# A change to a kernel

A Trainium2 kernel in Tile. Each change is traced through the code before it is run; then its result is given, and at the end why.

## The inputs

From the reference program:

~~~python
D_MODEL = 1024
BATCH = 1
SEQ = 512
DEPTH = 1
POOL_WINDOWS = (2, 4, 8, 16)
POOL_GROUPS = 4
POOL_W = D_MODEL // 2
POOL_GC = POOL_W // POOL_GROUPS
HEAD_DIM = 64
B_HEADS = 8
B_W = B_HEADS * HEAD_DIM
IDX_HEADS = 8
IDX_DIM = 32
DSA_TOPK = 256
C_HEADS = 8
C_KV_GROUPS = 2
C_W = C_HEADS * HEAD_DIM
KVW = C_KV_GROUPS * HEAD_DIM
CMP_LEN = 32
CMP_STRIDE = 16
SLC_LEN = 64
SLC_N = 16
WIN = 512
FORCE_BONUS = 1e4
N_BRANCH = 3
QBLK = 128
LN_EPS = 1e-5
NEG = -1e30
ALPHA = (2 * DEPTH) ** 0.25
BETA = (8 * DEPTH) ** -0.25
IN_WIDTHS = (POOL_W, POOL_W,
             B_W, HEAD_DIM, HEAD_DIM, B_W,
             IDX_HEADS * IDX_DIM, IDX_DIM, IDX_HEADS,
             C_W, KVW, KVW, KVW, KVW, KVW, KVW,
             C_HEADS * 3, C_W,
             N_BRANCH * D_MODEL)
N_IN = sum(IN_WIDTHS)
kernel_name = "hybrid_pool_dsa_nsa_deepnorm"
_drawn_inputs = setup_inputs
def setup_inputs(seed: int = 0) -> dict:
    key = jax.random.key(seed)
    ks = jax.random.split(key, 19)
    nrm = lambda k, shape, s: jax.random.normal(k, shape, jnp.float32) * s
    L, D = DEPTH, D_MODEL
    return {
        "x": nrm(ks[0], (BATCH, SEQ, D), 1.0),
        "w_in": nrm(ks[1], (L, D, N_IN), D ** -0.5),
        "b_in": nrm(ks[2], (L, N_IN), 0.02),
        "pool_w": nrm(ks[3], (L, POOL_GROUPS, POOL_GC, POOL_GC), POOL_GC ** -0.5),
        "pool_b": nrm(ks[4], (L, POOL_GROUPS, POOL_GC), 0.02),
        "pool_scale": 1.0 + nrm(ks[5], (L, POOL_W), 0.02),
        "cmp_pos_k": nrm(ks[6], (L, CMP_LEN, HEAD_DIM), 0.1),
        "cmp_pos_v": nrm(ks[7], (L, CMP_LEN, HEAD_DIM), 0.1),
        "cmp_w1_k": nrm(ks[8], (L, CMP_LEN * HEAD_DIM, HEAD_DIM), (CMP_LEN * HEAD_DIM) ** -0.5),
        "cmp_w2_k": nrm(ks[9], (L, HEAD_DIM, HEAD_DIM), HEAD_DIM ** -0.5),
        "cmp_w1_v": nrm(ks[10], (L, CMP_LEN * HEAD_DIM, HEAD_DIM), (CMP_LEN * HEAD_DIM) ** -0.5),
        "cmp_w2_v": nrm(ks[11], (L, HEAD_DIM, HEAD_DIM), HEAD_DIM ** -0.5),
        "w_proj_a": nrm(ks[12], (L, POOL_W, D), POOL_W ** -0.5 * BETA),
        "w_proj_b": nrm(ks[13], (L, B_W, D), B_W ** -0.5 * BETA),
        "w_proj_c": nrm(ks[14], (L, C_W, D), C_W ** -0.5 * BETA),
        "w_o": nrm(ks[15], (L, D, D), D ** -0.5 * BETA),
        "ln_g": 1.0 + nrm(ks[16], (L, D), 0.02),
        "ln_b": nrm(ks[17], (L, D), 0.02),
    }
def setup_inputs(seed=0):
    import zlib
    import numpy as np
    out = dict(_drawn_inputs(seed))
    spreads = {}
    factors = {'b_in': 8.0,
     'pool_b': 8.0,
     'pool_scale': 8.0,
     'cmp_pos_k': 8.0,
     'cmp_pos_v': 8.0,
     'cmp_w1_k': 8.0,
     'cmp_w2_k': 8.0,
     'cmp_w1_v': 4.354,
     'cmp_w2_v': 4.023,
     'w_proj_b': 3.043,
     'w_proj_c': 2.923,
     'ln_g': 2.86,
     'ln_b': 2.874}
    for name, (base, spread) in spreads.items():
        noise = np.random.default_rng([zlib.crc32(name.encode()), seed]).standard_normal(out[name].shape)
        drawn = base * np.exp(spread * noise) if base else spread * noise
        out[name] = __import__('jax').numpy.asarray(drawn.astype(out[name].dtype))
    for name, factor in factors.items():
        out[name] = (out[name] * factor).astype(out[name].dtype)
    return out
~~~

## The kernel

This version passes the check below.

~~~python
from contextlib import ExitStack
import concourse.bass as bass
import concourse.tile as tile
from concourse import mybir
from concourse._compat import with_exitstack
F32 = mybir.dt.float32
F32R = mybir.dt.float32r
BF = mybir.dt.bfloat16
F16 = mybir.dt.float16
AF = mybir.ActivationFunctionType
OP = mybir.AluOpType
AX = mybir.AxisListType
PSUM = bass.MemoryType.PSUM
S = 512
D = 1024
NT = S // 128
KT = D // 128
NEG = -1e30
MARK = -3e38
PSC = 2.0 ** 14
ALPHA = 2.0 ** 0.25
NV = 352
I_IQ, I_KK, I_CQ, I_KC, I_VC, I_CZ, I_BQ, I_BZ, I_AX, I_AZ, I_G = (
    1, 3, 5, 9, 10, 11, 15, 19, 23, 27, 31)
NTILES = I_G + 24
EARLY = (0, I_KK)
@with_exitstack
def trunk(ctx, tc, a, out, dbg=None):
    nc = tc.nc
    dbg = dbg or (lambda *_: None)
    cp = ctx.enter_context(tc.tile_pool(name="cp", bufs=1))
    bp = ctx.enter_context(tc.tile_pool(name="bp", bufs=1))
    sp = ctx.enter_context(tc.tile_pool(name="sp", bufs=2))
    pd = ctx.enter_context(tc.tile_pool(name="pd", bufs=2, space=PSUM))
    pm = ctx.enter_context(tc.tile_pool(name="pm", bufs=1, space=PSUM))
    pq = ctx.enter_context(tc.tile_pool(name="pq", bufs=3, space=PSUM))
    pv = ctx.enter_context(tc.tile_pool(name="pv", bufs=2, space=PSUM))
    BUFS = {"x": 8, "wst": 2, "wh": 2, "wl": 2, "s": 3, "p": 2, "pt": 2, "t": 19, "b": 6}
    def big(tag, name, dt=F32, shape=(128, 2, 512)):
        return bp.tile(list(shape), dt, tag=tag, name=name, bufs=BUFS[tag])
    def sm(name, n=8, bufs=4):
        return sp.tile([128, n], F32, tag=name, name=name, bufs=bufs)
    def dps(name):
        return pd.tile([128, 512], F32, tag="pd", name=name)
    def qps(name):
        return pq.tile([128, 512], F32, tag="pq", name=name)
    def mps(name):
        return pm.tile([128, 512], F32, tag="pm", name=name)
    def f(ap):
        return ap.bitcast(F32)
    def split(h, l, src):
        nc.scalar.activation(h, src, AF.Copy)
        nc.vector.tensor_sub(l, src, f(h))
    def mm3(ps, wh, wl, rh, rl, start, stop):
        nc.tensor.matmul(ps, wh, rh, start=start, stop=False)
        nc.tensor.matmul(ps, wh, rl, start=False, stop=False)
        nc.tensor.matmul(ps, wl, rh, start=False, stop=stop)
    def const(name):
        t = cp.tile(list(a[name].shape), F32, name=name)
        nc.sync.dma_start(t, a[name])
        return t
    POOL = [False]
    def load_w(src, n, tag="w"):
        st = big("wst", f"{tag}_st", F32, (128, 1024))
        h = big("wh", f"{tag}_h", F32R, (128, 1024))
        l = big("wl", f"{tag}_l", F32R, (128, 1024))
        with tc.high_priority():
            nc.sync.dma_start(st[:, :n], src)
            nc.scalar.activation(h[:, :n], st[:, :n], AF.Copy)
            eng = nc.gpsimd if POOL[0] else nc.vector
            eng.tensor_sub(l[:, :n], st[:, :n], f(h[:, :n]))
        return h, l
    xh = [big("x", f"xh{i}", F32R) for i in range(4)]
    xl = [big("x", f"xl{i}", F32R) for i in range(4)]
    early = {}
    xst = [big("pt", f"xst{i}", F32, (128, 4, 512)) for i in range(2)]
    def load_x(k):
        st = xst[k // 4][:, k % 4]
        dma = nc.sync.dma_start(st, a["xT"][:, k, :])
        split(xh[k // 2][:, k % 2, :], xl[k // 2][:, k % 2, :], st)
        return dma
    def load_early(i, c, n):
        if i not in early:
            early[i] = [big(t, f"w{i}{c}", d, (128, 1024)) for t, c, d in (
                ("s", "s", F32), ("t", "h", F32R), ("t", "l", F32R))]
        s = slice(c * 1024 // n, (c + 1) * 1024 // n)
        st, h, l = early[i]
        nc.sync.dma_start(st[:, s], a["wt"][i][:, s])
        split(h[:, s], l[:, s], st[:, s])
    bias = const("bias")
    with tc.high_priority():
        for k in "a01b23c4d567":
            if k in "abcd":
                load_early(EARLY["abcd".index(k) % 2], "abcd".index(k) // 2, 2)
            else:
                dma = load_x(int(k))
    ctx.enter_context(tc.issue_after(dma.ins))
    def X(part, k, s0=0, s1=S):
        return (xh, xl)[part][k // 2][:, k % 2, s0:s1]
    bhalf = cp.tile([128, NTILES], F32, name="bhalf")
    nc.vector.tensor_scalar(bhalf, bias, 0.5, None, op0=OP.mult)
    def dense(i, m=128, s0=0, ps=None):
        wh, wl = early[i][1:] if i in early else load_w(a["wt"][i], 1024, f"w{i}")
        ps = (ps or dps)(f"d{i}")
        n = S - s0
        for k in range(KT):
            w = slice(k * 128, k * 128 + m)
            mm3(ps[:m, :n], wh[:, w], wl[:, w], X(0, k, s0), X(1, k, s0), k == 0, k == KT - 1)
            yield
        return ps[:, :n], bias[:, i:i + 1]
    def hi(dst, src, b):
        nc.scalar.activation(dst, src, AF.Identity, bias=b)
    def lo(dst, src, b, h):
        nc.vector.scalar_tensor_tensor(dst, src, b, f(h), op0=OP.add, op1=OP.subtract)
    LOW, UPP = slice(0, 64), slice(64, 128)
    def keystack(name, ps, b, r):
        o = LOW if r == UPP else UPP
        kk = big("t", name, F32R)
        hi(kk[r, 0], ps[r], b[r])
        lo(kk[r, 1], ps[r], b[r], kk[r, 0])
        nc.gpsimd.tensor_copy(kk[o], f(kk[r]))
        return kk
    def keypair(g):
        ps, b = yield from dense(I_KK + g, ps=dps if g else qps)
        return [keystack(f"kk{g}{i}", ps, b, (LOW, UPP)[i]) for i in range(2)]
    def queries(i, name):
        ps, b = yield from dense(i)
        q = big("t", name, F32R)
        for hh, r, o in ((0, LOW, UPP), (1, UPP, LOW)):
            hi(q[r, hh], ps[r], b[r])
            lo(q[o, hh], ps[r], b[r], q[r, hh])
        return q
    VH = cp.tile([128, NT, 320], F16, name="vh")
    VL = cp.tile([128, NT, 320], F16, name="vl")
    IW = cp.tile([128, NT, 8], F32, name="iw")
    GS = cp.tile([128, NT, 24], F32, name="gs")
    vscale = cp.tile([128, 1], F32, name="vscale")
    yscale = cp.tile([128, 1], F32, name="yscale")
    ident = cp.tile([128, 128], F32, name="ident")
    def values():
        nc.sync.dma_start(ident, a["ident"])
        bve = big("b", "bve", F32, (128, NV))
        nc.sync.dma_start(bve, bass.AP(tensor=a["bve"].tensor, offset=a["bve"].offset, ap=[[0, 128], [1, NV]]))
        wv = []
        for c in range(4):
            st = big("ppss"[c], f"wvst{c}", F32, (128, 2, NV))
            h = big("t", f"wvh{c}", F32R, (128, 2, NV))
            l = big("t", f"wvl{c}", F32R, (128, 2, NV))
            with tc.high_priority():
                nc.sync.dma_start(st, a["wve"][:, 2 * c:2 * c + 2, :])
                split(h, l, st)
            wv.append((h, l))
        vv = [big("s", f"v32{i}", F32, (128, 2, NV)) for i in range(2)]
        mx = sm("vmx", NT, 1)
        for ts in ((0, 1, 2), (3,)):
            ps = {t: qps(f"ve{t}")[:, :NV] for t in ts}
            for k in range(KT):
                for t in ts:
                    mm3(ps[t], X(0, k, t * 128, t * 128 + 128), X(1, k, t * 128, t * 128 + 128),
                        wv[k // 2][0][:, k % 2, :], wv[k // 2][1][:, k % 2, :], k == 0, k == KT - 1)
                    yield
            for t in ts:
                v = vv[t // 2][:, t % 2]
                nc.vector.tensor_add(v, ps[t], bve)
                nc.vector.tensor_reduce(mx[:, t:t + 1], v[:, :320], AX.X, OP.max, apply_absolute_value=True)
            for t in ts:
                v = vv[t // 2][:, t % 2]
                nc.vector.tensor_scalar(IW[:, t], v[:, 320:328], 8 ** -0.5 * 32 ** -0.5, None, op0=OP.mult)
                nc.scalar.activation(GS[:, t], v[:, 328:352], AF.Tanh, scale=0.5)
        nc.vector.tensor_scalar(GS, GS, 1.0, PSC * 0.5, op0=OP.add, op1=OP.mult)
        VS.extend((vv, mx))
    VS = []
    def vscales():
        vv, mx = VS
        nc.vector.tensor_reduce(mx[:, :1], mx, AX.X, OP.max)
        vm = mps("vmt")[:, :128]
        nc.tensor.transpose(vm, mx[:, :1].to_broadcast([128, 128]), ident)
        e2 = sm("ve2", 1, 1)
        nc.vector.tensor_reduce(e2, vm, AX.X, OP.max)
        nc.vector.tensor_scalar(e2, e2, 2.0 ** -100, None, op0=OP.max)
        eb = sp.tile([128, 1], mybir.dt.uint32, name="eb", bufs=1)
        nc.vector.tensor_scalar(eb, e2.bitcast(mybir.dt.uint32), 0x7F800000, None, op0=OP.bitwise_and)
        nc.vector.reciprocal(vscale, eb.bitcast(F32))
        nc.vector.tensor_scalar(vscale, vscale, 2.0 ** 13, None, op0=OP.mult)
        nc.vector.tensor_scalar(yscale, eb.bitcast(F32), 2.0 ** -14 / PSC, None, op0=OP.mult)
        for i in range(2):
            t, v = slice(2 * i, 2 * i + 2), vv[i]
            nc.scalar.activation(VH[:, t], v[:, :, :320], AF.Copy, scale=vscale)
            nc.vector.scalar_tensor_tensor(VL[:, t], v[:, :, :320], vscale, VH[:, t], op0=OP.mult, op1=OP.subtract)
        yield
    KI = cp.tile([128, 512], F32R, name="ki")
    QI, KB, negm = [], [], {}
    def dsa_keys():
        ps, b = yield from dense(0, m=96, ps=qps)
        hi(KI[64:96], ps[64:96], b[64:96])
        lo(KI[96:128], ps[64:96], b[64:96], KI[64:96])
        nc.gpsimd.tensor_copy(KI[0:64], f(KI[64:128]))
        KB.append(keystack("kb", ps, b, LOW))
    def index_queries(i):
        ps, b = yield from dense(I_IQ + i, s0=128, ps=dps if i else qps)
        for hh in range(4):
            if hh % 2 == 0:
                q2 = big("t", f"qi{i}{hh}", F32R)
            q = q2[:, hh % 2, :384]
            r = [slice(32 * (hh ^ z), 32 * (hh ^ z) + 32) for z in range(4)]
            l, o = (r[2], r[3]) if hh % 2 == 0 else (r[3], r[2])
            nc.gpsimd.memset(f(q[o]), 0.0)
            hi(q[r[0]], ps[r[0]], b[r[0]])
            lo(q[l], ps[r[0]], b[r[0]], q[r[0]])
            nc.gpsimd.tensor_copy(q[r[1]], f(q[r[0]]))
            QI.append(q)
    def index_scores(j):
        n = (j + 1) * 128
        acc = cp.tile([128, n], F32, name=f"acc{j}")
        for h in range(8):
            ps = qps(f"is{j}{h}")[:, :n]
            nc.tensor.matmul(ps, QI[h][:, (j - 1) * 128:j * 128], KI[:, :n], start=True, stop=True)
            rel = big("b", "rel", F32, (128, 512))[:, :n]
            nc.scalar.activation(rel, ps, AF.Relu)
            if h == 0:
                nc.vector.tensor_scalar(acc, rel, IW[:, j, 0:1], None, op0=OP.mult)
            else:
                nc.vector.scalar_tensor_tensor(acc, rel, IW[:, j, h:h + 1], acc, op0=OP.mult, op1=OP.add)
            yield
        dg = acc[:, j * 128:n]
        nc.vector.tensor_add(dg, dg, cmask[:, 384:512])
        dbg(f"score{j}", acc)
        negm[j] = acc
    def topk_round(j):
        m8 = sm("m8", 8, 6)
        nc.vector.max(m8, negm[j])
        nc.vector.match_replace(negm[j], m8, negm[j], MARK)
    def topk_end(j):
        nc.vector.tensor_scalar(negm[j], negm[j], MARK, NEG, op0=OP.not_equal, op1=OP.mult)
        dbg(f"negm{j}", negm[j])
    KCH = cp.tile([128, 2, 32], F32R, name="kch")
    KCL = cp.tile([128, 2, 32], F32R, name="kcl")
    VC = [cp.tile([128, 2, 4, 64], BF, name=f"vc{p}") for p in range(3)]
    CP = {}
    def compress_in(i, nm):
        pos = const("pos" + nm)
        w1s = big("s", "w1s", F32, (128, 16, 64))
        w1h = big("t", "w1h", F32R, (128, 16, 64))
        w1l = big("t", "w1l", F32R, (128, 16, 64))
        nc.sync.dma_start(w1s, a["w1" + nm])
        split(w1h, w1l, w1s)
        ps, b = yield from dense(i)
        bk = big("s", "bk", F32, (128, 2, 31, 16))
        for g in range(2):
            r = (LOW, UPP)[g]
            for hf in range(2):
                nc.vector.scalar_tensor_tensor(
                    bk[64 * hf:64 * hf + 64, g],
                    ps[r, 16 * hf:16 * hf + 496].rearrange("p (n l) -> p n l", l=16), b[r],
                    pos[r, None, 16 * hf:16 * hf + 16].to_broadcast([64, 31, 16]),
                    op0=OP.add, op1=OP.add)
        bh = big("t", "bkh", F32R, (128, 62, 16))
        bl = big("t", "bkl", F32R, (128, 62, 16))
        split(bh, bl, bk.rearrange("p g n l -> p (g n) l"))
        CP[nm] = w1h, w1l, bh, bl
    def compress_mid(nm, m):
        w2s, w2h, w2l = (big("b", n, d, (64, m)) for n, d in (("w2s", F32), ("w2h", F32R), ("w2l", F32R)))
        nc.sync.dma_start(w2s, a["w2" + nm])
        split(w2h, w2l, w2s)
        w1h, w1l, bh, bl = CP[nm]
        ps = mps("cp" + nm)[:64, :62]
        for l in range(16):
            mm3(ps, w1h[:, l, :], w1l[:, l, :], bh[:, :, l], bl[:, :, l], l == 0, l == 15)
            if l % 4 == 3:
                yield
        th = sp.tile([64, 62], F32, name="th", bufs=1)
        nc.scalar.activation(th, ps, AF.Tanh, scale=0.5)
        z = big("b", "hz", F32, (64, 2, 4, 32))
        nc.vector.memset(z, 0.0)
        for g in range(2):
            c = slice(31 * g, 31 * g + 31)
            nc.vector.scalar_tensor_tensor(z[:, g, :, :31], th[:, None, c].to_broadcast([64, 4, 31]), 1.0,
                                           ps[:, None, c].to_broadcast([64, 4, 31]), op0=OP.add, op1=OP.mult)
        zh = big("b", "hth", F32R, (64, 2, 4, 32))
        zl = big("b", "htl", F32R, (64, 2, 4, 32))
        split(zh, zl, z)
        CP[nm] = zh, zl, w2h, w2l
    def compress_k():
        HH, HL, w2h, w2l = CP["k"]
        ps = mps("kc")[:, :64].rearrange("p (g n) -> p g n", g=2)
        mm3(ps, w2h, w2l, HH[:, :, 0, :], HL[:, :, 0, :], True, True)
        nc.scalar.activation(KCH, ps, AF.Copy, scale=0.5)
        nc.vector.scalar_tensor_tensor(KCL, ps, 0.5, f(KCH), op0=OP.mult, op1=OP.subtract)
        yield
    def compress_v():
        HH, HL, w2h, w2l = CP["v"]
        bmask = const("bmask")
        v32 = sp.tile([128, 2, 64], F32, name="vc32", bufs=1)
        ps = mps("vc")[:, :128].rearrange("p (g d) -> p g d", g=2)
        for g in range(2):
            mm3(ps[:, g], HH[:, g].rearrange("p r n -> p (r n)"), HL[:, g].rearrange("p r n -> p (r n)"),
                w2h, w2l, True, True)
        nc.vector.tensor_scalar(v32, ps, vscale, 0.5, op0=OP.mult, op1=OP.mult)
        for p in range(3):
            v1 = sp.tile([128, 2, 64], BF, name="vc1", bufs=2)
            nc.vector.tensor_copy(v1, v32)
            if p < 2:
                nc.vector.tensor_sub(v32, v32, v1)
            for g in range(2):
                nc.vector.tensor_mul(VC[p][:, g], v1[:, g, None, :].to_broadcast([128, 4, 64]),
                                     bmask[:, :, None].to_broadcast([128, 4, 64]))
        yield
    def silu2(i, dst):
        ps, b = yield from dense(i)
        nc.scalar.activation(dst, ps, AF.Tanh, scale=0.5, bias=bhalf[:, i:i + 1])
        nc.gpsimd.tensor_scalar(dst, dst, 1.0, 1.0, op0=OP.add, op1=OP.mult)
        nc.vector.scalar_tensor_tensor(dst, ps, b, dst, op0=OP.add, op1=OP.mult)
    class Unit:
        def __init__(self, nm, acc, j, Q, K, mask, vcol, gate, start):
            self.nm, self.acc, self.j, self.Q, self.K = nm, acc, j, Q, K
            self.mask, self.vcol, self.gate, self.start = mask, vcol, gate, start
            self.nsub = 1 if j < 2 else 2
            self.pt = None
        def front(self, u):
            nm, j, Q, K, gate = self.nm, self.j, self.Q, self.K, self.gate
            n, nk = (j + 1) * 128, j + 1
            nsub = self.nsub
            nh = 4 // nsub
            s = big("s", "s" + nm, F32, (128, nh, n))
            mx, den = sm("mx", 4), sm("den", 4)
            for i in range(nh):
                h = u * nh + i
                ps = qps("qk" + nm)[:, :n]
                q = Q[h // 2][:, h % 2, j * 128:(j + 1) * 128]
                nc.tensor.matmul(ps, q, K[:, 0, :n], start=True, stop=False)
                nc.tensor.matmul(ps, q, K[:, 1, :n], start=False, stop=True)
                nc.vector.tensor_tensor_reduce(s[:, i], ps, self.mask, 1.0, -3e38, OP.add, OP.max, mx[:, i:i + 1])
                yield
            nb = sm("nb", 4)
            nc.vector.tensor_scalar(nb[:, :nh], mx[:, :nh], -0.125, None, op0=OP.mult)
            for i in range(nh):
                nc.scalar.activation(s[:, i], s[:, i], AF.Exp, scale=0.125, bias=nb[:, i:i + 1],
                                     accum_out=den[:, i:i + 1])
            r = sm("r", 4)
            nc.vector.reciprocal(r[:, :nh], den[:, :nh])
            if gate is None:
                nc.vector.tensor_scalar(r[:, :nh], r[:, :nh], PSC, None, op0=OP.mult)
            else:
                nc.vector.tensor_mul(r[:, :nh], r[:, :nh], gate[:, u * nh:(u + 1) * nh])
            p = big("p", "p" + nm, F16, (128, 2, nh, n))
            for i in range(nh):
                nc.scalar.activation(p[:, 0, i], s[:, i], AF.Copy, scale=r[:, i:i + 1])
                self.last = nc.vector.scalar_tensor_tensor(p[:, 1, i], s[:, i], r[:, i:i + 1], p[:, 0, i],
                                                           op0=OP.mult, op1=OP.subtract)
            m = 2 * nh * nk
            if u == 0:
                self.pt = big("pt", "pt" + nm, F16, (128, nsub * m, 128))
            nc.sync.dma_start_transpose(self.pt[:, u * m:(u + 1) * m, :], p.rearrange("p z i n -> p (z i n)"))
        def back(self):
            if self.nsub == 1:
                pw = self.pt.rearrange("p (z s i k) t -> p z i k s t", z=2, s=2, i=2)
            else:
                pw = self.pt.rearrange("p (s z i k) t -> p z i k s t", s=2, z=2, i=2)
            start = self.start
            for k in range(self.j + 1):
                for z, v in ((0, VH), (0, VL), (1, VH)):
                    for hf in range(2):
                        nc.tensor.matmul(self.acc[64 * hf:64 * hf + 64], v[:, k, self.vcol:self.vcol + 64],
                                         pw[:, z, hf, k], start=start, stop=False, skip_group_check=True)
                    start = False
                yield
    def cmp_probs(g, Q):
        ps = mps("sc").rearrange("p (j h n) -> p j h n", j=4, h=4)
        for j in range(NT):
            yield
            for h in range(4):
                q = Q[h // 2][:, h % 2, j * 128:(j + 1) * 128]
                nc.tensor.matmul(ps[:, j, h, :], q, KCH[:, g, :], start=True, stop=False)
                nc.tensor.matmul(ps[:, j, h, :], q, KCL[:, g, :], start=False, stop=True)
        s = big("b", "cs", F32, (128, 4, 4, 32))
        for j in range(NT):
            nc.vector.tensor_add(s[:, j], ps[:, j], mcmp[:, j, None, :].to_broadcast([128, 4, 32]))
        sv = s.rearrange("p j h n -> p (j h) n")
        mx, den, r = sm("cmx", 16, 1), sm("cden", 16, 1), sm("cr", 16, 1)
        nc.vector.tensor_reduce(mx, sv, AX.X, OP.max)
        nc.vector.tensor_sub(sv, sv, mx[:, :, None].to_broadcast([128, 16, 32]))
        nc.scalar.activation(sv, sv, AF.Exp, scale=0.125)
        nc.vector.tensor_reduce(den, sv, AX.X, OP.add)
        nc.vector.reciprocal(r, den)
        rv = r.rearrange("p (j h) -> p j h", h=4)
        nc.vector.tensor_mul(rv, rv, GS[:, :, 12 * g:12 * g + 12:3])
        nc.vector.tensor_scalar(rv[:, 0], rv[:, 0], rowv, None, op0=OP.mult)
        nc.vector.tensor_mul(sv, sv, r[:, :, None].to_broadcast([128, 16, 32]))
        p = big("b", "cpp", F16, (128, 2, 512))
        s2 = s.rearrange("p j h n -> p (j h n)")
        nc.scalar.activation(p[:, 0], s2, AF.Copy)
        nc.vector.tensor_sub(p[:, 1], s2, p[:, 0])
        pt = sp.tile([128, 8, 128], F16, name="cpt", bufs=1)
        nc.sync.dma_start_transpose(pt, p.rearrange("p z n -> p (z n)"))
        return pt
    def cmp_av(acc, j, g, pt):
        for e in range(2):
            for z, vp in ((0, 0), (0, 1), (0, 2), (1, 0), (1, 1)):
                nc.tensor.matmul(acc[:, e, :], VC[vp][:, g, 2 * e:2 * e + 2, :].rearrange("p a d -> p (a d)"),
                                 pt[:, 4 * z + j, :], start=False, stop=False, skip_group_check=True)
    def finish(acc, j, Z, y):
        c = slice(j * 128, j * 128 + 128)
        nc.vector.scalar_tensor_tensor(y[:, :, c], acc, yscale, Z[:, :, c], op0=OP.mult, op1=OP.mult)
    def psum_acc(name):
        return pv.tile([128, 2, 128], F32, tag="pv", name=name)
    YA = []
    PL = {}
    def pool_setup():
        plw = big("b", "plw", F32, (128, 4, 128))
        nc.sync.dma_start(plw, a["pool_w"])
        pl = big("t", "plhl", F32R, (128, 2, 4, 128))
        split(pl[:, 0], pl[:, 1], plw)
        PL["w"] = pl
        for n in ("pool_b", "pool_scale", "rcnt"):
            PL[n] = const(n)
    def pool_x(g):
        w = 2 << g
        ps, b = yield from dense(I_AX + g)
        x0 = big("b", "x0", F32, (128, 512))
        nc.scalar.activation(x0, ps, AF.Identity, bias=b)
        cur = x0
        for i in range(g + 1):
            nxt = big("b", "xs", F32, (128, 512))
            sft = 1 << i
            nc.gpsimd.tensor_add(nxt[:, sft:], cur[:, sft:], cur[:, :S - sft])
            nc.gpsimd.tensor_copy(nxt[:, :sft], cur[:, :sft])
            cur = nxt
        e = sm("pe", 16, 1)
        nc.vector.tensor_mul(e[:, :w - 1], cur[:, :w - 1], PL["rcnt"][:, :w - 1])
        nc.vector.tensor_sub(e[:, :w - 1], e[:, :w - 1], x0[:, :w - 1])
        nc.vector.scalar_tensor_tensor(x0, cur, 1.0 / w, x0, op0=OP.mult, op1=OP.subtract)
        nc.vector.tensor_copy(x0[:, :w - 1], e[:, :w - 1])
        PL["x", g] = x0
    def pool_z(g):
        z = PL["z", g] = big("b", "za", F32, (128, 512))
        yield from silu2(I_AZ + g, z)
        nc.gpsimd.tensor_scalar(z, z, PL["pool_scale"][:, g:g + 1], 0.5, op0=OP.mult, op1=OP.mult)
    def pool_y(g):
        z = PL["z", g]
        ph, pl = big("b", "ph", F32R, (128, 512)), big("b", "pl", F32R, (128, 512))
        split(ph, pl, PL["x", g])
        ps = mps("pool")
        mm3(ps, PL["w"][:, 0, g], PL["w"][:, 1, g], ph, pl, True, True)
        yield
        nc.vector.scalar_tensor_tensor(z, ps, PL["pool_b"][:, g:g + 1], z, op0=OP.add, op1=OP.mult)
        if g % 2 == 0:
            YA.append((big("t", f"yah{g}", F32R), big("t", f"yal{g}", F32R)))
        split(YA[g // 2][0][:, g % 2], YA[g // 2][1][:, g % 2], z)
        dbg(f"ya{g}", z)
    M32 = []
    def gate_d(d, br):
        i = I_G + 3 * d + br
        ps, b = yield from dense(i)
        t = big("b", "tg", F32, (128, 512))
        nc.scalar.activation(t, ps, AF.Tanh, scale=0.5, bias=bhalf[:, i:i + 1])
        return t
    def branch_d(d, br, Y, t, dst):
        wh, wl = load_w(a["wp"][br, d], 512, f"wp{br}")
        ps = dps("pp")
        for e in range(4):
            w = slice(e * 128, e * 128 + 128)
            yh, yl = Y[e // 2]
            mm3(ps, wh[:, w], wl[:, w], yh[:, e % 2], yl[:, e % 2], e == 0, e == 3)
            yield
        nc.vector.scalar_tensor_tensor(dst, t, 1.0, ps, op0=OP.add, op1=OP.mult)
    tg, YS, MH, ML = {}, {}, [], []
    def merge_g(br, d):
        tg[br, d] = yield from gate_d(d, br)
    def merge(br, d):
        if d + 1 < KT:
            yield from merge_g(br, d + 1)
        t = tg[br, d]
        if br == 0:
            if d % 2 == 0:
                M32.append(big("t", f"m{d}"))
            yield from branch_d(d, 0, YA, t, M32[d // 2][:, d % 2])
        else:
            yield from branch_d(d, br, YS[br], t, t)
            m = M32[d // 2][:, d % 2]
            nc.gpsimd.tensor_add(m, m, t)
            if br == 1:
                if d == 0:
                    MH.extend(big("pt", f"mh{i}", F32R, (128, 4, 512)) for i in range(2))
                    ML.extend(big(t, f"ml{i}", F32R) for i, t in enumerate("sspp"))
                split(MH[d // 4][:, d % 4], ML[d // 2][:, d % 2], m)
                dbg(f"m{d}", m)
    def split_y(br, src):
        YS[br] = []
        for g in range(2):
            h, l = big("t", f"yh{br}{g}", F32R), big("t", f"yl{br}{g}", F32R)
            split(h, l, src[g])
            YS[br].append((h, l))
    kk, qc, qb, zc, zb, cpt = {}, {}, {}, {}, {}, {}
    YC, YB = [], []
    def gate(d, g, i, e, name):
        if e == 0:
            d[g] = big("t", name)
        yield from silu2(i, d[g][:, e])
    def f_kk(g):
        kk[g] = yield from keypair(g)
    def f_qc(g, e):
        q = yield from queries(I_CQ + 2 * g + e, f"cq{g}{e}")
        qc.setdefault(g, []).append(q)
    def f_qb(g, e):
        q = yield from queries(I_BQ + 2 * g + e, f"bq{g}{e}")
        qb.setdefault(g, []).append(q)
    def f_zc(g, e):
        yield from gate(zc, g, I_CZ + 2 * g + e, e, f"zc{g}")
    def f_zb(g, e):
        yield from gate(zb, g, I_BZ + 2 * g + e, e, f"zb{g}")
    def f_cp(g):
        cpt[g] = yield from cmp_probs(g, qc[g])
    def f_pool():
        pool_setup()
        return
        yield
    flags = set()
    class Stream:
        def __init__(self, items):
            self.items, self.cur, self.credit, self.done = list(items), None, 0.0, set()
        def step(self, n=1.0):
            self.credit += n
            while self.credit >= 1:
                if self.cur is None:
                    while self.items and isinstance(self.items[0], str) and self.items[0] in flags:
                        self.items.pop(0)
                    if not self.items or isinstance(self.items[0], str):
                        self.credit = 0
                        return False
                    self.key = self.items.pop(0)
                    self.cur = self.key[0](*self.key[1:])
                try:
                    next(self.cur)
                    self.credit -= 1
                except StopIteration:
                    self.cur = None
                    self.done.add((self.key[0].__name__, *(z for z in self.key[1:] if isinstance(z, int))))
            return True
        def until(self, *keys):
            while any(k not in self.done for k in keys):
                assert self.step(1.0), keys
        def rest(self):
            while self.step(1.0):
                pass
    cmask = const("cmask")
    ctx.enter_context(tc.manual_schedule(engines={mybir.EngineType.PE}))
    st = Stream([(dsa_keys,)])
    st2 = Stream([(f_kk, 0)])
    for n in (2, 1, 1, 1, 1, 1, 2):
        for _ in range(n):
            st.step()
        for _ in range(n):
            st2.step()
    Stream([(index_queries, 0), (f_qc, 0, 0), (index_queries, 1), (f_qc, 0, 1), (values,)]).rest()
    mcmp, rowv = const("mcmp"), const("rowv")
    POOL[0] = True
    F = Stream([(compress_in, I_KC, "k"), (vscales,), (compress_in, I_VC, "v"), (f_zc, 0, 0), (compress_mid, "k", 128),
                (f_zc, 0, 1), (compress_k,), (compress_mid, "v", 64), (f_qc, 1, 0), (compress_v,), (f_cp, 0),
                (f_qc, 1, 1), (f_kk, 1), (f_pool,), (pool_x, 0), (pool_z, 0), (pool_x, 1), (pool_z, 1), (pool_y, 0),
                (pool_x, 2), (pool_y, 1), (pool_z, 2), (pool_x, 3), (pool_y, 2), (pool_z, 3), (merge_g, 0, 0),
                (pool_y, 3), (f_zc, 1, 0), (f_zc, 1, 1), (f_cp, 1), "c0"] +
               [(merge, 0, d) for d in range(4)] +
               [(f_qb, 0, 0), (f_qb, 0, 1), (f_zb, 0, 0), (f_zb, 0, 1)] +
               [(merge, 0, d) for d in range(4, KT)] +
               [(merge_g, 2, 0), "c1", (f_qb, 1, 0), (f_qb, 1, 1), (f_zb, 1, 0), (f_zb, 1, 1)] +
               [(merge, 2, d) for d in range(KT)])
    ix = Stream([(index_scores, j) for j in (1, 2, 3)])
    while ix.step():
        F.step(1.5)
    rounds = [(topk_round, j) for _ in range(16) for j in (1, 2, 3)] + [(topk_end, j) for j in (1, 2, 3)]
    tkn = [0.0]
    def tk(n):
        tkn[0] += n
        while rounds and tkn[0] >= 1:
            tkn[0] -= 1
            fn, j = rounds.pop(0)
            fn(j)
    work = []
    for g in range(2):
        for j in (3, 2, 1, 0):
            for br in range(2):
                work.append(("c", g, j, br))
    for g in range(2):
        for j in range(NT):
            work.append(("b", g, j, 0))
    LAG = 2
    backs = []
    accs = {}
    nsub = 0
    def tick(n):
        F.step(n)
    def flush(limit):
        while backs and backs[0][0] <= limit:
            _, un, w = backs.pop(0)
            kind, g, j, br = w
            for _ in un.back():
                tick(RATE[kind] * 0.1)
            if kind == "b":
                F.until(("f_zb", g, 0), ("f_zb", g, 1))
                finish(un.acc, j, zb[g], YB[g])
            elif br == 1:
                F.until(("f_cp", g), ("compress_v",), ("f_zc", g, 0), ("f_zc", g, 1))
                cmp_av(un.acc, j, g, cpt[g])
                finish(un.acc, j, zc[g], YC[g])
                if j == 0:
                    flags.add(f"c{g}")
                    if g == 1:
                        split_y(2, YC)
    RATE = {"c": 11.0, "b": 10.0}
    for w in work:
        kind, g, j, br = w
        if kind == "c":
            if br == 0:
                accs[w[:3]] = psum_acc(f"yc{g}{j}")
            F.until(*([("f_kk", g)] if g else []), *([("f_qc", g, e) for e in range(2)] if g else []))
            if j == 3 and br == 0:
                YC.append(big("t", f"yc{g}"))
            gv = GS[:, j, :].rearrange("p (h b) -> p h b", b=3)
            un = Unit(f"c{g}{j}{br}", accs[w[:3]], j, qc[g], kk[g][br], cmask[:, (3 - j) * 128:],
                      64 + 128 * br + 64 * g, gv[:, 4 * g:4 * g + 4, 1 + br], br == 0)
        else:
            F.until(("f_qb", g, 0), ("f_qb", g, 1))
            if j == 0:
                YB.append(big("t", f"yb{g}"))
            if j:
                tk(100)
            un = Unit(f"b{g}{j}", psum_acc(f"yb{g}{j}"), j, qb[g], KB[0], cmask[:, 384:] if j == 0 else negm[j],
                      0, None, True)
        for u in range(un.nsub):
            for _ in un.front(u):
                tick(RATE[kind] * 0.6 / (4 // un.nsub))
            with tc.issue_after(un.last.ins):
                tk(2.3)
            nsub += 1
            tick(RATE[kind] * 0.15)
            flush(nsub - LAG)
        backs.append((nsub, un, w))
    flush(1000)
    F.rest()
    POOL[0] = False
    split_y(1, YB)
    R = Stream([(merge_g, 1, 0)] + [(merge, 1, d) for d in range(KT)])
    R.rest()
    lng, lnb = big("t", "lng", F32, (128, 1024)), big("t", "lnb", F32, (128, 1024))
    for t_, nme in ((lng, "ln_g"), (lnb, "ln_b")):
        nc.sync.dma_start(t_, bass.AP(tensor=a[nme].tensor, offset=a[nme].offset, ap=[[0, 128], [1, D]]))
    Zt = [big(t, f"z{i}", F32, (128, 1024)) for i, t in enumerate("tttt")]
    for t in range(NT):
        nc.sync.dma_start(Zt[t], a["x"][t * 128:(t + 1) * 128, :])
        nc.gpsimd.tensor_scalar(Zt[t], Zt[t], ALPHA, 1.0, op0=OP.mult, op1=OP.mult)
    for hf in range(2):
        WO = []
        for c in range(4):
            h, l = big("x", f"woh{hf}{c}", F32R), big("x", f"wol{hf}{c}", F32R)
            st = big("wst", "wo_st", F32)
            nc.sync.dma_start(st, a["wo"][hf, c])
            split(h, l, st)
            WO.append((h, l))
        for t in range(NT):
            ps = dps("wo")
            c = slice(t * 128, (t + 1) * 128)
            for k in range(KT):
                wh, wl = WO[k // 2]
                mm3(ps, MH[k // 4][:, k % 4, c], ML[k // 2][:, k % 2, c], wh[:, k % 2], wl[:, k % 2],
                    k == 0, k == KT - 1)
            z = Zt[t][:, hf * 512:(hf + 1) * 512]
            nc.vector.scalar_tensor_tensor(z, ps, 0.5, z, op0=OP.mult, op1=OP.add)
            if hf == 0:
                continue
            z = Zt[t]
            st = sm("bst", 12)
            for q in range(2):
                nc.vector.bn_stats(st[:, 6 * q:6 * q + 6], z[:, 512 * q:512 * q + 512])
            mv, ve, y, e = sm("mv", 2), sm("ve", 1), sm("rs", 1), sm("nw", 1)
            nc.vector.bn_aggr(mv, st)
            nc.vector.tensor_scalar(ve, mv[:, 1:2], 1e-5, None, op0=OP.add)
            nc.scalar.activation(y, ve, AF.Sqrt)
            nc.vector.reciprocal(y, y)
            nc.vector.tensor_mul(e, y, y)
            nc.vector.tensor_mul(e, e, ve)
            nc.vector.tensor_scalar(e, e, -0.5, 1.5, op0=OP.mult, op1=OP.add)
            nc.vector.tensor_mul(y, y, e)
            for q in range(2):
                c = slice(512 * q, 512 * q + 512)
                nc.vector.scalar_tensor_tensor(z[:, c], z[:, c], mv[:, 0:1], lng[:, c], op0=OP.subtract, op1=OP.mult)
            for q in range(2):
                c = slice(512 * q, 512 * q + 512)
                nc.vector.scalar_tensor_tensor(z[:, c], z[:, c], y, lnb[:, c], op0=OP.mult, op1=OP.add)
                nc.sync.dma_start(out[t * 128:(t + 1) * 128, c], z[:, c])
def layout(v):
    import numpy as np
    v = {k: np.asarray(x) for k, x in v.items()}
    x, w, b = v["x"][0], v["w_in"][0], v["b_in"][0]
    names = ["a_x", "a_z", "b_q", "b_k", "b_v", "b_z", "i_q", "i_k", "i_w", "c_q", "c_kc", "c_vc", "c_ks",
             "c_vs", "c_kw", "c_vw", "c_g", "c_z", "g"]
    widths = [512, 512, 512, 64, 64, 512, 256, 32, 8, 512, 128, 128, 128, 128, 128, 128, 24, 512, 3072]
    col, o = {}, 0
    for n, wd in zip(names, widths):
        col[n] = np.arange(o, o + wd)
        o += wd
    tiles = [np.concatenate([col["b_k"], col["i_k"], col["i_k"]])]
    tiles += np.split(col["i_q"], 2)
    for g in range(2):
        tiles.append(np.concatenate([col[n][64 * g:64 * g + 64] for n in ("c_ks", "c_kw")]))
    for n in ("c_q", "c_kc", "c_vc", "c_z", "b_q", "b_z", "a_x", "a_z"):
        tiles += np.split(col[n], len(col[n]) // 128)
    for d in range(8):
        tiles += [col["g"][1024 * br + 128 * d:1024 * br + 128 * d + 128] for br in range(3)]
    ix = np.stack(tiles)
    vi = np.concatenate([col[n] for n in ("b_v", "c_vs", "c_vw", "i_w", "c_g")])
    c = np.ascontiguousarray
    r = {
        "x": x,
        "xT": c(x.T.reshape(8, 128, S).transpose(1, 0, 2)),
        "wt": c(w.reshape(8, 128, -1)[:, :, ix].transpose(2, 1, 0, 3).reshape(NTILES, 128, 1024)),
        "bias": c(b[ix].T),
        "wve": c(w[:, vi].reshape(8, 128, NV).transpose(1, 0, 2)),
        "bve": c(b[vi]),
        "wp": c(np.stack([v[n][0] for n in ("w_proj_a", "w_proj_b", "w_proj_c")])
                .reshape(3, 4, 128, 8, 128).transpose(0, 3, 2, 1, 4).reshape(3, 8, 128, 512)),
        "wo": c(v["w_o"][0].reshape(4, 2, 128, 2, 512).transpose(3, 0, 2, 1, 4).reshape(2, 4, 128, 1024)),
        "pool_w": c(v["pool_w"][0].transpose(1, 0, 2)),
        "pool_b": c(v["pool_b"][0].T),
        "pool_scale": c(v["pool_scale"][0].reshape(4, 128).T),
        "ln_g": v["ln_g"][0], "ln_b": v["ln_b"][0],
    }
    for n in "kv":
        p = v["cmp_pos_" + n][0].T
        r["pos" + n] = c(np.concatenate([p, p]))
        r["w1" + n] = c(v["cmp_w1_" + n][0].reshape(2, 16, 64, 64).transpose(0, 2, 1, 3).reshape(128, 16, 64))
    r["w2k"] = c(np.concatenate([v["cmp_w2_k"][0]] * 2, 1))
    r["w2v"] = c(v["cmp_w2_v"][0])
    f4 = np.float32
    t = np.arange(128)
    r["cmask"] = np.concatenate([np.zeros((128, 384), f4), np.where(t[None] <= t[:, None], 0, NEG).astype(f4)], 1)
    r["ident"] = np.eye(128, dtype=f4)
    n = np.arange(32)
    tt = (np.arange(4)[None, :] * 128 + t[:, None])[:, :, None]
    r["mcmp"] = np.where((16 * n + 31 <= tt) & (n < 31), 0, NEG).astype(f4)
    r["rowv"] = (t >= 31).astype(f4)[:, None]
    r["bmask"] = (t[:, None] // 32 == np.arange(4)[None]).astype(f4)
    r["rcnt"] = c(np.broadcast_to((1.0 / np.arange(1, 17)).astype(f4), (128, 16)))
    return {k: c(x) for k, x in r.items()}
def kernel(**inputs):
    import concourse.bacc as _bacc
    from concourse.bass_utils import run_bass_kernel_spmd as _run
    nc = _bacc.Bacc("TRN2", target_bir_lowering=False, num_devices=1)
    arrays, args = {}, {}
    for name, v in layout(inputs).items():
        arrays[f"in_{name}_dram"] = v
        args[name] = nc.dram_tensor(f"in_{name}_dram", v.shape, mybir.dt.from_np(v.dtype), kind="ExternalInput").ap()
    out = nc.dram_tensor("out_0_dram", (S, D), F32, kind="ExternalOutput").ap()
    with tile.TileContext(nc, schedule_with_timeline_sim=True) as tc:
        trunk(tc, args, out)
    r = _run(nc, [arrays], core_ids=[0])
    return r.results[0]["out_0_dram"].reshape(1, S, D)
~~~

## The check

Each version is built for the chip and then run in the instruction-level simulator with its race detector on. The run must end, and the outputs must be finite and agree with the reference within bounds. A version can fail by a data race, a semaphore race, a deadlock, NaN or inf, wrong values, a read of memory that it has not written, or a refusal by the build. The simulator fills memory that was never written with NaN and refuses most reads of bytes that still belong to an earlier tile. Tile gives a tile its slot at its first write; tiles of one tag take their slots in the order in which the code first writes them, while other ready work may be reordered; a deadlock over slots is found when the kernel is built.

## Change 1, to the kernel above

~~~diff
--- before.py
+++ after.py
@@ -137,11 +137,8 @@
     vscale = cp.tile([128, 1], F32, name="vscale")
     yscale = cp.tile([128, 1], F32, name="yscale")
     ident = cp.tile([128, 128], F32, name="ident")
-    def values():
-        nc.sync.dma_start(ident, a["ident"])
-        bve = big("b", "bve", F32, (128, NV))
-        nc.sync.dma_start(bve, bass.AP(tensor=a["bve"].tensor, offset=a["bve"].offset, ap=[[0, 128], [1, NV]]))
-        wv = []
+    WV = []
+    def values_load():
         for c in range(4):
             st = big("ppss"[c], f"wvst{c}", F32, (128, 2, NV))
             h = big("t", f"wvh{c}", F32R, (128, 2, NV))
@@ -149,7 +146,11 @@
             with tc.high_priority():
                 nc.sync.dma_start(st, a["wve"][:, 2 * c:2 * c + 2, :])
                 split(h, l, st)
-            wv.append((h, l))
+            WV.append((h, l))
+    def values():
+        nc.sync.dma_start(ident, a["ident"])
+        bve = big("b", "bve", F32, (128, NV))
+        nc.sync.dma_start(bve, bass.AP(tensor=a["bve"].tensor, offset=a["bve"].offset, ap=[[0, 128], [1, NV]]))
         vv = [big("s", f"v32{i}", F32, (128, 2, NV)) for i in range(2)]
         mx = sm("vmx", NT, 1)
         for ts in ((0, 1, 2), (3,)):
@@ -157,7 +158,7 @@
             for k in range(KT):
                 for t in ts:
                     mm3(ps[t], X(0, k, t * 128, t * 128 + 128), X(1, k, t * 128, t * 128 + 128),
-                        wv[k // 2][0][:, k % 2, :], wv[k // 2][1][:, k % 2, :], k == 0, k == KT - 1)
+                        WV[k // 2][0][:, k % 2, :], WV[k // 2][1][:, k % 2, :], k == 0, k == KT - 1)
                     yield
             for t in ts:
                 v = vv[t // 2][:, t % 2]
@@ -173,7 +174,7 @@
     def vscales():
         vv, mx = VS
         nc.vector.tensor_reduce(mx[:, :1], mx, AX.X, OP.max)
-        vm = mps("vmt")[:, :128]
+        vm = qps("vmt")[:, :128]
         nc.tensor.transpose(vm, mx[:, :1].to_broadcast([128, 128]), ident)
         e2 = sm("ve2", 1, 1)
         nc.vector.tensor_reduce(e2, vm, AX.X, OP.max)
@@ -207,7 +208,7 @@
             nc.gpsimd.memset(f(q[o]), 0.0)
             hi(q[r[0]], ps[r[0]], b[r[0]])
             lo(q[l], ps[r[0]], b[r[0]], q[r[0]])
-            nc.gpsimd.tensor_copy(q[r[1]], f(q[r[0]]))
+            hi(q[r[1]], ps[r[0]], b[r[0]])
             QI.append(q)
     def index_scores(j):
         n = (j + 1) * 128
@@ -258,10 +259,13 @@
         bl = big("t", "bkl", F32R, (128, 62, 16))
         split(bh, bl, bk.rearrange("p g n l -> p (g n) l"))
         CP[nm] = w1h, w1l, bh, bl
-    def compress_mid(nm, m):
-        w2s, w2h, w2l = (big("b", n, d, (64, m)) for n, d in (("w2s", F32), ("w2h", F32R), ("w2l", F32R)))
+    def compress_w2(nm, m):
+        w2s = big("b", "w2s", F32, (64, m))
+        w2h, w2l = (cp.tile([64, m], F32R, name=n + nm) for n in ("w2h", "w2l"))
         nc.sync.dma_start(w2s, a["w2" + nm])
         split(w2h, w2l, w2s)
+        return w2h, w2l
+    def compress_mid(nm):
         w1h, w1l, bh, bl = CP[nm]
         ps = mps("cp" + nm)[:64, :62]
         for l in range(16):
@@ -279,19 +283,19 @@
         zh = big("b", "hth", F32R, (64, 2, 4, 32))
         zl = big("b", "htl", F32R, (64, 2, 4, 32))
         split(zh, zl, z)
-        CP[nm] = zh, zl, w2h, w2l
+        CP[nm] = zh, zl
     def compress_k():
-        HH, HL, w2h, w2l = CP["k"]
-        ps = mps("kc")[:, :64].rearrange("p (g n) -> p g n", g=2)
+        HH, HL, w2h, w2l = CP["k"] + W2[0]
+        ps = qps("kc")[:, :64].rearrange("p (g n) -> p g n", g=2)
         mm3(ps, w2h, w2l, HH[:, :, 0, :], HL[:, :, 0, :], True, True)
         nc.scalar.activation(KCH, ps, AF.Copy, scale=0.5)
         nc.vector.scalar_tensor_tensor(KCL, ps, 0.5, f(KCH), op0=OP.mult, op1=OP.subtract)
         yield
     def compress_v():
-        HH, HL, w2h, w2l = CP["v"]
+        HH, HL, w2h, w2l = CP["v"] + W2[1]
         bmask = const("bmask")
         v32 = sp.tile([128, 2, 64], F32, name="vc32", bufs=1)
-        ps = mps("vc")[:, :128].rearrange("p (g d) -> p g d", g=2)
+        ps = qps("vc")[:, :128].rearrange("p (g d) -> p g d", g=2)
         for g in range(2):
             mm3(ps[:, g], HH[:, g].rearrange("p r n -> p (r n)"), HL[:, g].rearrange("p r n -> p (r n)"),
                 w2h, w2l, True, True)
@@ -544,6 +548,8 @@
                 pass
     cmask = const("cmask")
     ctx.enter_context(tc.manual_schedule(engines={mybir.EngineType.PE}))
+    values_load()
+    W2 = [compress_w2("k", 128), compress_w2("v", 64)]
     st = Stream([(dsa_keys,)])
     st2 = Stream([(f_kk, 0)])
     for n in (2, 1, 1, 1, 1, 1, 2):
@@ -554,13 +560,14 @@
     Stream([(index_queries, 0), (f_qc, 0, 0), (index_queries, 1), (f_qc, 0, 1), (values,)]).rest()
     mcmp, rowv = const("mcmp"), const("rowv")
     POOL[0] = True
-    F = Stream([(compress_in, I_KC, "k"), (vscales,), (compress_in, I_VC, "v"), (f_zc, 0, 0), (compress_mid, "k", 128),
-                (f_zc, 0, 1), (compress_k,), (compress_mid, "v", 64), (f_qc, 1, 0), (compress_v,), (f_cp, 0),
-                (f_qc, 1, 1), (f_kk, 1), (f_pool,), (pool_x, 0), (pool_z, 0), (pool_x, 1), (pool_z, 1), (pool_y, 0),
-                (pool_x, 2), (pool_y, 1), (pool_z, 2), (pool_x, 3), (pool_y, 2), (pool_z, 3), (merge_g, 0, 0),
-                (pool_y, 3), (f_zc, 1, 0), (f_zc, 1, 1), (f_cp, 1), "c0"] +
+    F = Stream([(compress_in, I_KC, "k"), (vscales,), (compress_in, I_VC, "v"), (f_zc, 0, 0), (f_zc, 0, 1),
+                (compress_mid, "k"), (f_qc, 1, 0), (compress_mid, "v"), (compress_k,),
+                (f_qc, 1, 1), (f_pool,), (compress_v,), (f_cp, 0),
+                (pool_x, 0), (f_kk, 1), (pool_x, 1), (pool_z, 0), (f_zc, 1, 0), (pool_z, 1), (pool_y, 0), (pool_x, 2),
+                (f_zc, 1, 1), (pool_y, 1), (pool_z, 2), (f_cp, 1), (pool_x, 3), (merge_g, 0, 0), (pool_z, 3), (pool_y, 2),
+                (f_qb, 0, 0), (pool_y, 3), "c0"] +
                [(merge, 0, d) for d in range(4)] +
-               [(f_qb, 0, 0), (f_qb, 0, 1), (f_zb, 0, 0), (f_zb, 0, 1)] +
+               [(f_qb, 0, 1), (f_zb, 0, 0), (f_zb, 0, 1)] +
                [(merge, 0, d) for d in range(4, KT)] +
                [(merge_g, 2, 0), "c1", (f_qb, 1, 0), (f_qb, 1, 1), (f_zb, 1, 0), (f_zb, 1, 1)] +
                [(merge, 2, d) for d in range(KT)])
~~~

### Trace

1. The diff, hunk by hunk.
 - `values_load` takes the `wvst` tiles (tags `p`, `p`, `s`, `s`) and eight `t` tiles out of `values`, into list `WV`.
 - `values` reads `WV`.
 - `vscales` moves `vmt` from the one `pm` bank to `pq`.
 - `index_queries` replaces a Pool copy by a second `hi` from PSUM.
 - `compress_w2` stages through tag `b` (`w2s`) and keeps `w2h`/`w2l` in pool `cp`.
 - `compress_mid` loses the weights, and `CP[nm]` becomes a pair.
 - `compress_k` and `compress_v` add `W2` and use `qps`.
 - `values_load()` and `W2` now run before the first stream.
 - Stream `F` is reordered, touching tags `b` (6 slots) and `t` (19 slots), `pm` and `pq`.

2. Does `WV` have its writers before its reads? `values_load()` runs ahead of the Stream holding `(values,)`, and each trip appends `(h, l)` after `split(h, l, st)`. Trips c = 0..3 give entries 0..3, and `WV[k // 2]` with k = 0..7 reads exactly those. The name is bound before the call. This closes.

3. Does moving eight `t` tiles earlier overrun 19 slots? `early` holds 4, `wvh`/`wvl` bring 12, `kb` and two `kk` 15, `qi00` and `qi02` 17, `cq00` 18, `qi10` 19, `qi12` 20, `cq01` 21. The 20th and 21st take slots of `early`, whose last readers are the matmuls of `dsa_keys` and `f_kk`, earlier in PE program order. For tag `s`, two early stages and `wvst2` fill 3 slots; `wvst3` takes a stage that its own split has released. No cycle here.

4. Is the new `hi(q[r[1]], ps[r[0]], b[r[0]])` legal and complete? ScalarE may read PSUM and write SBUF. With hh = 0, r[0] is 0:32 and r[1] is 32:64; with hh = 3, r[0] is 96:128 and r[1] is 64:96. Input and bias share partitions and the output moves by a 32-partition block. The value equals what the copy delivered, and `r[0]`, `l`, `o`, `r[1]` still cover all four blocks. This closes.

5. Are `w2h`/`w2l` written under distinct names? `n + nm` gives `w2hk`, `w2lk`, `w2hv`, `w2lv`, each written by `split` after the DMA into `w2s`. `W2[0]` has m = 128, `W2[1]` has m = 64, matching `mm3` in `compress_k` and `compress_v`. Tuple addition gives four names. Both `w2s` tiles are freed by their split. Closed by those writes.

6. Space: the `bp` slots total 32768 + 24576 + 12288 + 8192 + 16384 + 77824 + 12288 = 184320 bytes. Pool `cp` was about 19764 and grows by 2·512 + 2·256 = 1536, to about 21300. Pool `sp` with padding is about 5150. The sum is near 210800, against about 208 KiB usable as the Trainium skill's SBUF page gives it. It fits, narrowly.

7. PSUM: 2 + 1 + 3 + 2 = 8 banks as before. `vmt`, `kc` and `vc` each hold a `pq` slot only until their vector or scalar readers finish, and those do not depend on later PE work. In `compress_v` both g groups end before the read. Nothing new arises.

8. Does the `F` order keep data before use? `vscales` precedes `compress_v`; `compress_mid "k"` precedes `compress_k`, which precedes `f_cp 0`; `f_pool` precedes every pool item. `f_qc 1 0`, `f_qc 1 1` and `compress_k` precede `f_cp 1`. `pool_y g` follows `pool_x g` and `pool_z g` for all four g. Names are sound.

9. Do `t` slots survive the new order before `"c0"`? Long-lived there: `kb`, `kk0` 2, `cq0` 2, `zc0`, `cq1` 2, `plhl`, `kk1` 2, `yc0`, four `ya`, `zc1`, `qb00`, which is 18 of 19. `yc1` is first written in a `finish` after `"c0"`. Closed with one to spare.

10. Tag `b`, 6 slots, early part of `F`. Both mids now precede `compress_k`: `hth`, `htl` of k, then `hz`, `hth`, `htl` of v, 5 live; `plw` joins after k's pair and `hz` are gone. Then `pool_x 0` leaves `x0_0`; `pool_x 1` peaks at 4; `pool_z 0` and `pool_z 1` add two `za`, making 4 live; `pool_y 0` adds `ph`, `pl`: exactly 6. After it, `x0_1` and `za1` remain.

11. Tag `b`, middle part. `pool_x 2` peaks at 2 + `x0_2` + two `xs` = 5. `pool_y 1` holds `x0_1`, `za1`, `x0_2`, `ph`, `pl`, 5, and leaves `x0_2`. `pool_z 2` adds `za2`. `f_cp 1` adds `cs`, `cpp`, 4, both then freed. `pool_x 3` peaks at 5 and leaves `x0_2`, `za2`, `x0_3`.

12. Tag `b`, the new tail: `(merge_g, 0, 0), (pool_z, 3), (pool_y, 2)`. `gate_d` writes `tg` from `big("b", "tg", ...)`, kept in `tg[0, 0]` until `(merge, 0, 0)`, beyond `"c0"`: 4 live. `pool_z 3` writes `za3`, kept until `pool_y 3`: 5 live. `pool_y 2` runs `split(ph, pl, PL["x", g])`: the activation writes `ph` into slot 6. Then `nc.vector.tensor_sub(l, src, f(h))` must write `pl`, a seventh tile.

13. Can any of the six be released before that subtraction? `x0_2` is its own `src`. `ph` is its other input and later a matmul operand. `za2` is read by the later `scalar_tensor_tensor` in `pool_y 2`, which needs the matmul that needs `pl`. `x0_3` and `za3` wait for `pool_y 3`. `tg` waits for `merge 0 0`. Those later steps first-write further `b` tiles or run after these PE instructions in manual order. Every holder therefore waits on `pl`.

14. Is this truly new? In the earlier order `pool_y 2` came before `pool_z 3` and `merge_g`: `x0_2`, `za2`, `x0_3`, `ph`, `pl`, 5 live. At `pool_y 3` it was `x0_3`, `za3`, `tg`, `ph`, `pl`, also 5. The overrun comes only from the reordering.

15. Weighing: the moved loads, bank changes, extra `hi` and resident weights all close. The count of 7 against `"b": 6` depends on code order of first writes, not on timing, so it holds on every schedule. The expected outcome is a slot deadlock at `pl` of `pool_y 2`, found when the kernel is built.

Verdict before the run: it deadlocks (chance of passing: 4 in 100).

### Result

The version deadlocked.

~~~text
DeadlockException: Deadlock detected!
Tile cpt_2062 (needed by I-2063, InstDmaTransposeAnt from kernel.py::398) is waiting for a slot of tag 'cpt' (without tag= or offset=, a tile's tag is its name) of pool 'sp' (bufs=1); all of that tag's slots are held by cpt_1238.
Tile wp0_h_2485 (needed by I-2488, InstActivation from kernel.py::69) is waiting for a slot of tag 'wh' of pool 'bp' (bufs=2); all of that tag's slots are held by w15_h_2323, w34_h_2420.
Tile ph_2309 (needed by I-2311, InstActivation from kernel.py::52) is waiting for a slot of tag 'b' of pool 'bp' (bufs=6); all of that tag's slots are held by cpp_2059, tg_2234, x0_1790, x0_2126, za_1896, za_2236.
Tile wp0_st_2592 (needed by I-2595, InstDMACopy from kernel.py::68) is waiting for a slot of tag 'wst' of pool 'bp' (bufs=2); all of that tag's slots are held by w37_st_2508, wp0_st_2484.
If the tiles on a line above must be live at the same time, raise bufs= for their tag or give some of them another tag.
  line 760, in kernel: with tile.TileContext(nc, schedule_with_timeline_sim=True) as tc:
~~~

## Trying a fix

Step 12 counted seven `b` tiles at `pool_y 2`, but the message stops one tile earlier: `ph_2309` waits while `cpp_2059`, `tg_2234`, `x0_1790`, `x0_2126`, `za_1896` and `za_2236` hold all six slots. Step 11 took `cpp` as freed. It is not: its transpose writes `cpt_2062`, whose single slot `cpt_1238` keeps until the last group 0 `cmp_av`. That call precedes flag `"c0"` and follows `pool_y 2` in PE order, so the cycle closes. The reordered `F` caused both halves: `f_cp 1` ahead of pool work, and `merge_g 0 0` with `pool_z 3` ahead of `pool_y 2`. Without `cpp`, `pl` would still be a seventh tile. A repair must remove both overlaps. Order does so without space; a seventh slot would leave `pl` an eighth tile.

~~~diff
--- before.py
+++ after.py
@@ -565,6 +565,6 @@
                 (f_qc, 1, 1), (f_pool,), (compress_v,), (f_cp, 0),
                 (pool_x, 0), (f_kk, 1), (pool_x, 1), (pool_z, 0), (f_zc, 1, 0), (pool_z, 1), (pool_y, 0), (pool_x, 2),
-                (f_zc, 1, 1), (pool_y, 1), (pool_z, 2), (f_cp, 1), (pool_x, 3), (merge_g, 0, 0), (pool_z, 3), (pool_y, 2),
-                (f_qb, 0, 0), (pool_y, 3), "c0"] +
+                (f_zc, 1, 1), (pool_y, 1), (pool_z, 2), (pool_x, 3), (pool_y, 2), (merge_g, 0, 0), (pool_z, 3),
+                (f_qb, 0, 0), (pool_y, 3), (f_cp, 1), "c0"] +
                [(merge, 0, d) for d in range(4)] +
                [(f_qb, 0, 1), (f_zb, 0, 0), (f_zb, 0, 1)] +
~~~

`pool_x 3` peaks at five `b` tiles, `pool_y 2` holds `x0_2`, `za2`, `x0_3`, `ph`, `pl`, and `pool_y 3` holds `x0_3`, `za3`, `tg`, `ph`, `pl`: five each. `f_cp 1` then has `tg`, `cs`, `cpp`, and no later `F` item runs before `"c0"`. The peak of six remains at `pool_y 0`. Space is unchanged. The remaining risk is a second fault hidden behind the deadlock, such as the `t` count of 18 in 19 or a value error. Chance of passing: 88 in 100.

The patched version passed the check.

The run confirms that the new order of `F` builds and gives values within bounds in the simulator; the patched version was not run on a chip. The patch moves `f_cp 1` and `pool_y 2` together, so its run alone does not prove either move by itself. "A repair must remove both overlaps" is too strong by the count of tag `b`. With `pool_y 2` moved and `f_cp 1` left in place, `cpp` stays live, and `pool_x 3`, `pool_y 2` and `pool_y 3` each reach exactly six. With `f_cp 1` moved alone, `pool_y 2` still needs seven. The patch cures the fault for the check. It gives up the early start of `f_cp 1`, and of `merge_g 0 0` and `pool_z 3` before `pool_y 2`. The change's other moves stay.

## Why change 1 failed

The rule is that a tag's live tiles, counted in the code's order of first writes, must fit its `bufs` wherever every holder's release waits for the tile that needs the slot, directly or behind work in the manual PE order that needs that tile. It follows from the slot rules stated under the check. In the first kernel `(f_cp, 1)` stood last before `"c0"`, so no pool item came between `cpp` and its release, and `pool_y 2` preceded both `pool_z 3` and `merge_g 0 0`.

On a chip. The build stops while the instructions are being ordered, so no program exists and nothing reaches a chip.

The trace in hindsight. The forecast was right. Step 12 decided it, by counting `tg` and `za3` into tag `b` before `pool_y 2`; that count overfills the tag even without `cpp`, but one holder was missed.

Step 11, "`cs`, `cpp`, 4, both then freed", is false of `cpp`, so `pool_x 3` peaks at 6, not 5. Step 12's "4 live" and "5 live" are then 5 and 6. Its "writes `ph` into slot 6" is false, since `ph` itself waits, and `pl` would be an eighth tile, not "a seventh". Step 13's list of holders wrongly includes `ph` and omits `cpp`. Step 15's "slot deadlock at `pl`" and "count of 7" should read `ph` and 8.

To carry over. When work items are reordered around a tag with few slots, recount its live tiles at each item. Keep a tile counted while the transfer that reads it waits for a slot of another tag, as `cpp` did behind `cpt` with `bufs=1`.
